# Two modulated layers: gated linear attention, gated recurrence, squared-ReLU MLPs

A Trainium2 kernel in Tile, and a series of changes to it. Each change is traced through the code, then its result is given.

Weights are streamed by DMA into raw slots, split into a high and a low F32R part by `split` or `both`, and multiplied on the tensor engine as three products per pair. From the first `outproj` on, PSUM tiles come from the tags `mm` (six slots) and `aux` (two slots) of pool `ps2`, each tile one 2 KiB bank. The second layer's MLP, `smlp`, computes each hidden block by seven half-size products, `p1` to `p7`, whose partial sums lie in `e`, `g` and the SBUF tiles `z`. The results are squared after a ReLU, split into `f` tiles, and summed over 16 blocks into five accumulators `acc[t]`, once for each half of the output columns. Tile derives the waits from tile accesses and slot reuse.

## The inputs

The reference program's inputs, by name, type and shape:

~~~text
x_prompt: float32 [1, 128, 1024]
x_sample: float32 [1, 512, 1024]
c: float32 [1, 1024]
state_gla: float32 [1, 1, 2, 4, 64, 128]
state_rglru: float32 [1, 1, 2, 1024]
c_ctx: float32 [1024]
mod_w: float32 [2, 1024, 6144]
mod_b: float32 [2, 6144]
norm_g: float32 [2, 4, 1024]
mlp_w1: float32 [2, 1024, 4096]
mlp_b1: float32 [2, 4096]
mlp_w2: float32 [2, 4096, 1024]
mlp_b2: float32 [2, 1024]
ev_w_in: float32 [1, 1024, 2592]
ev_w_out: float32 [1, 1024, 1024]
sgu_ln_g: float32 [1, 512]
sgu_ln_b: float32 [1, 512]
sgu_ws: float32 [1, 4, 128, 128]
sgu_bs: float32 [1, 4, 128]
gla_gate_w2: float32 [1, 2, 16, 256]
gla_gate_b: float32 [1, 2, 256]
gla_norm_g: float32 [1, 512]
rg_w_in: float32 [1, 1024, 2048]
rg_conv_w: float32 [1, 4, 1024]
rg_conv_b: float32 [1, 1024]
rg_wa: float32 [1, 2, 16, 64, 64]
rg_ba: float32 [1, 2, 1024]
rg_wx: float32 [1, 2, 16, 64, 64]
rg_bx: float32 [1, 2, 1024]
rg_L: float32 [1, 2, 1024]
rg_w_out: float32 [1, 1024, 1024]
~~~

## The kernel

This version passes the check below. Parts that the changes do not touch are left out, as marked.

~~~python
from contextlib import ExitStack
import numpy as np
import concourse.bass as bass
import concourse.bacc as bacc
import concourse.tile as tile
from concourse import mybir
from concourse.bass_utils import run_bass_kernel_spmd
F32 = mybir.dt.float32
F32R = mybir.dt.float32r
BF16 = mybir.dt.bfloat16
I32 = mybir.dt.int32
U8 = mybir.dt.uint8
AF = mybir.ActivationFunctionType
OP = mybir.AluOpType
AX = mybir.AxisListType
PSUM = bass.MemoryType.PSUM
DRAM = bass.MemoryType.DRAM
P = 128
D = 1024
KD = 8
T = 640
NS = 512
NT = 5
GR = ((0, 384), (384, 256))
HT = T // 2
EPS = 1e-6
NG = 0
MB = NG + 64
B1 = MB + 96
GB = B1 + 64
GN = GB + 4
CW = GN + 4
CB = CW + 32
BA = CB + 8
BX = BA + 16
LM = BX + 16
RS = LM + 16
LG = RS + 16
LB = LG + 4
NCOL = LB + 4
SQRT = "sqrt_and_others"
SILU = "silu_and_others"
GELU = "gelu_apprx_tanh_and_others"
LNEXP = "natural_log_exp_and_others"
EXPTANH = "exp_and_others"
SIGM = "sigmoid_and_others"
RG_STEPS = tuple((s[0], int(s[1])) for s in
                 "k0 x6 g1 c2 k1 x7 b0 b1 o0 b2 g2 c3 k2 b3 o1 b4 b5 o2 b6 g3 e0 b7 h0 h1 h2 y0 k3 o3 h3".split())
RG_ORDER = (("g", 0),) + tuple(s for s in RG_STEPS if s[0] in "xbg")
def halves(x):
    return x.rearrange("p (a b) -> p a b", a=2)
def toks(t):
    return slice(t * P, (t + 1) * P)
class Pair:
    def __init__(self, a, b):
        self.parts = a, b
    def __getitem__(self, i):
        return self.parts[i[1]][i[0], i[2]]
class Net:
# ... lines 60 to 85 left out
    def pool(self, name, es=None, bufs=1, side=None):
        return (es or self.es).enter_context(
            self.tc.tile_pool(name=name, bufs=bufs, reuse_waits="tile", side=side))
    def psum_pool(self, name, es, mm, aux):
        self.ps = es.enter_context(self.tc.tile_pool(name=name, bufs=1, space=PSUM, reuse_waits="tile"))
        self.nmm, self.naux = mm, aux
    def mm(self):
        return self.ps.tile([P, 512], F32, name="mm", tag="mm", bufs=self.nmm)
    def aux(self):
        return self.ps.tile([P, 512], F32, name="aux", tag="aux", bufs=self.naux)
    def raw(self):
        slot = self.rfree.pop(0)
        self.rfree.append(slot)
        return self.raw_tile(slot)
    def raw_tile(self, slot):
        pool, tag = slot
        return self.views[slot] if pool is None else pool.tile([P, D], F32, name="raw", tag=tag, bufs=1)
    def hold(self):
        slot = self.rfree.pop(0)
        r = self.raw_tile(slot)
        self.rheld[id(r)] = r, slot
        return r
    def drop(self, *rs):
        for r in rs:
            slot = self.rheld.pop(id(r))[1]
            if slot not in self.rgone:
                self.rfree.append(slot)
    def lend(self, name, ap, n):
        slots = [(None, f"{name}{i}") for i in range(n)]
        for i, slot in enumerate(slots):
            self.views[slot] = ap[:, i * D:(i + 1) * D]
        self.rfree.extend(slots)
        return slots
    def give_back(self, slots):
        self.rgone |= set(slots)
        self.rfree = [x for x in self.rfree if x not in slots]
    def unused(self, slots):
        assert not [x for _, x in self.rheld.values() if x in slots]
    def col(self, i, n=1):
        return self.cols[:, i:i + n]
    def tact(self, tset, *args, **kw):
        nc, tc = self.nc, self.tc
        if tset != self.tabset:
            with ExitStack() as es:
                if self.tab is not None:
                    es.enter_context(tc.issue_after(self.tab.ins))
                self.tab = nc.scalar.preload_act_table_set(tset)
# ... lines 133 to 135 left out
    def add_slots(self, cls, pool, n, tag=None):
        have = sum(1 for x in self.where.values() if x[1] is pool)
        free = self.slots.setdefault(cls, [])
        have += sum(1 for x in free if x[0] is pool)
        free.extend((pool, f"{tag or cls}{i}") for i in range(have, n))
    def load(self, src):
        r = self.raw()
        self.nc.sync.dma_start(r, src)
        return r
    def prep(self, upto=None):
        nc = self.nc
        while self.nprep < len(self.plan):
# ... lines 148 to 150 left out
            if not free:
                assert upto is None or i > upto, (i, cls)
                return
            pool, tag = free.pop(0)
            if pool is self.rw:
                w = self.rws[tag]
            else:
                w = pool.tile([P, 2, D], F32R, name="w", tag=tag)
            if isinstance(src, tuple):
# ... lines 160 to 165 left out
                try:
                    self.begun.pop(i)[0].send(w)
                except StopIteration:
                    pass
            elif i in self.ready:
                nc.gpsimd.dma_start(w, src)
            else:
                r = self.early.pop(0) if self.early else self.load(src)
                self.split(w[:, 0, :], w[:, 1, :], r)
            self.tiles[i] = w
            self.where[i] = (cls, pool, tag)
            self.nprep += 1
    def begin(self, i):
        if i in self.begun:
            return True
        f, n = self.plan[i][0]
        if len(self.rfree) < n:
            return False
        g = f()
        next(g)
        self.begun[i] = [g, False]
        return True
    def middle(self, i):
        b = self.begun.get(i)
        if b and not b[1]:
            b[1] = True
            next(b[0])
    def retire(self, pool):
        for cls, free in self.slots.items():
            self.slots[cls] = [x for x in free if x[0] is not pool]
        for i, (cls, pl, tag) in self.where.items():
            if pl is pool:
                self.where[i] = (cls, None, None)
    def slab(self, i):
        self.prep(i)
        return self.tiles[i]
    def done(self, *idx):
        for i in idx:
            cls, pool, tag = self.where.pop(i)
            del self.tiles[i]
            if pool is not None:
                self.slots[cls].append((pool, tag))
        self.prep()
    def split(self, d1, d2, x):
        return self.nc.scalar.copy(d1, x), self.nc.vector.tensor_tensor(d2, x, d1.bitcast(F32), OP.subtract)
    def mm3(self, ps, w1, w2, x1, x2, start, stop):
        nc = self.nc
        nc.tensor.matmul(ps, w1, x1, start=start, stop=False)
        nc.tensor.matmul(ps, w1, x2, start=False, stop=False)
        nc.tensor.matmul(ps, w2, x1, start=False, stop=stop)
    def proj_k(self, ps, w, k, s, n):
        kc = slice(k * P, (k + 1) * P)
        self.mm3(ps, w[:, 0, kc], w[:, 1, kc], self.h1[:, k, s:s + n], self.h2[:, k, s:s + n], k == 0, k == KD - 1)
# ... lines 219 to 227 left out
    def proj_group(self, i, g, use, a):
        s, n = g
        w, ps = self.slab(i), self.mm()[:, :n]
        for k in range(KD):
            self.proj_k(ps, w, k, s, n)
        use(a, s, n, ps)
    def proj_groups(self, i0, n, use, then=None, gr=GR):
        for a in range(n):
            self.proj_group(i0 + a, gr[0], use, a)
        for a in range(n):
            self.proj_group(i0 + a, gr[1], use, a)
            self.done(i0 + a)
            if then:
                then(a)
    def mod_tile(self, l, j):
        nc = self.nc
        r = self.raw()
        nc.sync.dma_start(r, self.A["modw"][l * 48 + j])
        for c in range(2):
            nc.vector.scalar_tensor_tensor(self.junk, r, 1.0, self.cond[:, c, :], op0=OP.mult, op1=OP.mult,
                                           accum_out=self.modacc[:, l * 48 + j, c:c + 1])
    def mod_fin(self, l, part, k0=0, n=KD, acc=None):
        nc = self.nc
        j = l * 48 + part * 8 + k0
# ... lines 252 to 268 left out
        def fin():
            last()
            self.mod_fin(l, part)
# ... lines 272 to 275 left out
    def tick(self, n=1):
        for _ in range(n):
# ... lines 278 to 282 left out
            if self.ahead and self.ticks >= 16 and self.ticks % 9 in (7, 8, 0):
                src, dst = self.ahead.pop(0)
                w = self.stage.tile([P, 2, D], F32R, name="w", tag="w")
                self.split(w[:, 0, :], w[:, 1, :], self.load(src))
                self.nc.sync.dma_start(dst, w.bitcast(F32))
    def put_rows(self, key, v):
        nc = self.nc
        ps = self.aux()
        nc.tensor.transpose(ps[:2 * KD, :P], v.rearrange("p k c -> p (k c)"), self.ident)
        r = self.small.tile([2 * KD, P], F32, name="gr", tag="gr", bufs=1)
        nc.scalar.copy(r, ps[:2 * KD, :P])
        g = self.grows[key] = self.dram.tile([KD, 2, P], F32, name="rows")
        nc.sync.dma_start(g.rearrange("k c q -> (k c) q"), r)
    def get_rows(self, key, dst):
        g = self.grows[key].rearrange("k c q -> c k q")
        for c in range(2):
            self.nc.sync.dma_start(dst[c].rearrange("p (k q) -> p k q", k=KD),
                                   g[c:c + 1, :, :].to_broadcast([P, KD, P]))
    def gate_rows(self, wp, l, part):
        grow = wp.tile([P, 2, D], F32, name="grow", tag="grow", bufs=1)
        grow = [grow[:, c, :] for c in range(2)]
        self.get_rows((l, part), grow)
        return grow
    def rstd(self, ss, n, w=1):
        nc = self.nc
        sd = self.small.tile([P, w], F32, name="sd", tag=f"sd{w}")
        rs = self.small.tile([P, w], F32, name="rs", tag=f"rs{w}")
        self.tact(SQRT, sd, ss, AF.Sqrt, bias=self.epsc, scale=1.0 / n)
        nc.vector.reciprocal(rs, sd)
        return rs
    def sumsq(self, x, scr):
        ss = self.small.tile([P, 1], F32, name="ss", tag="ss")
        self.nc.scalar.activation(scr, x, AF.Square, accum_out=ss)
        return ss
    def transposed(self, xn):
        for q in range(2):
            ps = self.aux()
            for i in range(4):
                k = q * 4 + i
                self.nc.tensor.transpose(ps[:, i * P:(i + 1) * P], xn[:, k * P:(k + 1) * P], self.ident)
            yield q, ps
    def chain(self, t, y, scr, x, grow, wp, nxt):
        nc = self.nc
        c = 0 if t < 4 else 1
        ss = self.small.tile([P, 3], F32, name="ss2", tag="ss2")
        for h in range(2):
            nc.scalar.activation(self.ajunk[:, :512], y[h], AF.Square, accum_out=ss[:, h:h + 1])
            nc.vector.tensor_tensor(scr[:, h, :], y[h], grow[c][:, h * 512:(h + 1) * 512], OP.mult)
        nc.vector.tensor_tensor(ss[:, 2:3], ss[:, 0:1], ss[:, 1:2], OP.add)
        rs = self.rstd(ss[:, 2:3], D)
        s2 = scr.rearrange("p a b -> p (a b)")
        if nxt is None:
            dst = self.A["y_sample"][t * P:(t + 1) * P, :] if t < 4 else self.A["y_prompt"]
            for h in range(2):
                hc = slice(h * 512, (h + 1) * 512)
                nc.vector.scalar_tensor_tensor(x[:, hc], scr[:, h, :], rs, x[:, hc], op0=OP.mult, op1=OP.add)
                nc.sync.dma_start(dst[:, hc], x[:, hc])
            return
        nc.vector.scalar_tensor_tensor(x, s2, rs, x, op0=OP.mult, op1=OP.add)
        if self.hraw is not None:
            nc.sync.dma_start(self.xd[t], x)
        l, part = nxt
        rs = self.rstd(self.sumsq(x, self.ajunk), D)
        nc.scalar.activation(s2, x, AF.Copy, scale=rs)
        if self.hraw is None:
            h = wp.tile([P, KD, P], F32, name="hf", tag="hf", bufs=2)
        else:
            h = None
        for q, ps in self.transposed(s2):
            for i in range(4):
                k = q * 4 + i
                sc = self.modv[:, l * 6 + part + 1, k, c:c + 1]
                sh = self.modv[:, l * 6 + part, k, c:c + 1]
                pi = ps[:, i * P:(i + 1) * P]
                hk = self.hraw[q][:, i, toks(t)] if h is None else h[:, k, :]
                if i < 2:
                    nc.vector.tensor_scalar(hk, pi, sc, sh, op0=OP.mult, op1=OP.add)
                else:
                    nc.scalar.activation(hk, pi, AF.Identity, bias=sh, scale=sc)
        if self.hraw is None:
            self.split(self.h1[:, :, toks(t)], self.h2[:, :, toks(t)], h)
        elif t * P < HT:
            tk = slice(t * P, min(t * P + P, HT))
            for a, hr in enumerate(self.hraw):
                ks = slice(4 * a, 4 * a + 4)
                self.gate = self.split(self.h1[:, ks, tk], self.h2[:, ks, tk], hr[:, :, tk])
    def start(self):
# ... lines 370 to 381 left out
        rtab = n0.tile([8, 512], F32, name="rtab")
        nc.sync.dma_start(rtab, A["rtab"])
        rsel = n0.tile([8, 512], F32, name="rsel")
        nc.sync.dma_start(rsel, A["rsel"])
        ccol = c.tile([P, KD, 2], F32, name="ccol")
        nc.sync.dma_start(ccol, A["ccol"])
        xs = [n0.tile([P, D], F32, name=f"x0{t}") for t in range(NT)]
        nc.sync.dma_start(xs[0], A["xs"][toks(0), :])
        ctab = n0.tile([P, 512], F32, name="ctab")
        nc.sync.dma_start(ctab, A["ctab"])
        self.ident = c.tile([P, P], F32, name="ident")
# ... lines 393 to 395 left out
        self.cols = c.tile([P, NCOL], F32, name="cols")
        nc.sync.dma_start(self.cols, A["cols"])
        self.epsc = c.tile([P, 1], F32, name="epsc")
        nc.vector.memset(self.epsc, EPS)
        self.onec = c.tile([P, 1], F32, name="onec")
        nc.vector.memset(self.onec, 1.0)
        self.modacc = c.tile([P, 96, 2], F32, name="modacc")
        self.modv = c.tile([P, 12, KD, 2], F32, name="modv")
        self.rgc = c.tile([P, 64], F32, name="rgc")
        self.ajunk = c.tile([P, D], BF16, name="ajunk")
        self.h1 = self.ht.tile([P, KD, T], F32R, name="h1", tag="h1")
        self.h2 = self.ht.tile([P, KD, T], F32R, name="h2", tag="h2")
        self.cond = cp.tile([P, 2, D], F32, name="cond")
        self.junk = cp.tile([P, D], BF16, name="junk")
        self.lrw = n0.tile([P, KD, 2, 32], F32R, name="lrw")
        self.add_slots("b", self.slabp, 3)
        cpad = n0.tile([P, KD, 32], F32, name="cpad")
# ... lines 413 to 415 left out
        csel = n0.tile([P, 2], F32, name="csel")
        nc.vector.tensor_reduce(csel, self.ident.rearrange("p (j q) -> p q j", j=4)[:, 0:2, :], AX.X, OP.add)
        xn = n0.tile([P, KD, T], F32, name="xnT")
        mods = []
        def modload(k):
            a = n0.tile([P, KD, 2 * P], F32, name="m01", tag="m01", bufs=5)
            nc.sync.dma_start(a, A["mod01"][k])
            mods.append(a)
# ... lines 424 to 428 left out
        def part_a(k):
            ps = self.aux()[:, :2 * P]
            for kk in range(KD):
                j = kk % 4
                nc.tensor.matmul(ps[32 * j:32 * j + 32, :], cpad[:, kk, :], mods[k][:, kk, :], start=kk < 4,
                                 stop=kk >= 4, tile_position=(0, 32 * j))
            rows[k] = n0.tile([P, 2 * P], F32, name="mrow", tag="mrow", bufs=4)
            nc.scalar.copy(rows[k], ps)
# ... lines 437 to 447 left out
        def norm_a(t):
            x = xs[t]
            if t < 4:
                nc.vector.tensor_tensor(x[:, 0:512], x[:, 0:512], prow[t], OP.add)
                nc.vector.tensor_tensor(x[:, 512:], x[:, 512:], ctab, OP.add)
            sd = self.small.tile([P, 1], F32, name="sd", tag="sd1")
            self.tact(SQRT, sd, self.sumsq(x, self.ajunk), AF.Sqrt, bias=self.epsc, scale=1.0 / D)
            sds.append(sd)
        def norm_b(t):
            x = xs[t]
            rs = self.small.tile([P, 1], F32, name="rs", tag="rs1")
# ... lines 459 to 470 left out
        lraw = n0.tile([P, KD, 32], F32, name="lraw")
# ... lines 472 to 501 left out
    def even(self):
# ... lines 503 to 527 left out
        sg = ma.tile([P, 4, T], F32, name="sg")
        sv = ma.tile([P, 4, T], F32, name="sv")
        gw = ma.tile([64, 4, P], F32, name="gw")
        nc.sync.dma_start(gw, A["gw"])
        cmask = ma.tile([P, T], BF16, name="cmask")
        nc.vector.memset(cmask, 1.0)
        nc.vector.memset(cmask.rearrange("p (c i) -> p c i", i=64)[:, :, 0:1], 0.0)
        amask = ma.tile([P, 512], U8, name="amask")
# ... lines 536 to 538 left out
        wst = ma.tile([P, 512], F32, name="wst")
        nc.sync.dma_start(wst, A["wst"])
        attm = []
        for i in range(2):
            a = mb.tile([P, 512], F32, name=f"attm{i}")
# ... lines 544 to 546 left out
        for d in range(2):
            a = mb.tile([P, 2, T], F32, name=f"qe{d}")
# ... lines 549 to 551 left out
            a = mb.tile([P, NT, 2, P], F32, name=f"kdt{d}")
# ... lines 553 to 555 left out
        vv = mb.tile([P, NT, 512], F32, name="vv")
        def qk():
            return [ep.tile([P, T], F32, name=n, tag=n) for n in ("q", "k")]
        scales = (0.125, 1.0)
        lr = ep.tile([64, T], F32, name="lr")
# ... lines 561 to 583 left out
        def vvals(t, ps):
            nc.scalar.copy(vv[:, t, :], ps)
            if t in (1,2):
                kds.pop(0)()
# ... lines 588 to 615 left out
        brow = lp.tile([P, 512], F32, name="brow")
        nc.sync.dma_start(brow, A["bs"].to_broadcast([P, 512]))
        ones = lp.tile([P, P], F32, name="ones")
# ... lines 619 to 626 left out
        vst = self.small.tile([P, 3, NT], F32, name="vst", tag="vst", bufs=1)
        def vgate(t, ps):
            vg = lp.tile([P, 512], F32, name="vg", tag=f"vg{t}")
# ... lines 630 to 655 left out
        for m in range(4):
            ut = up.tile([P, T], F32, name="ut", tag="ut", bufs=2)
# ... lines 658 to 670 left out
    def gla_loga(self, p, ep, lr, gw):
        nc = self.nc
        tmp = []
        for d in range(2):
            gb = self.col(GB + d * 2 + p)
            t1 = ep.tile([P, T], F32, name="t1", tag="t1")
            la = ep.tile([P, T], F32, name="la", tag=f"la{d}")
# ... lines 678 to 688 left out
    def gla_gates(self, tmp, mb, ep, q, k, cmask, qe, kdt):
        nc = self.nc
        out = []
        for d in range(2):
            la = tmp[d]
            b = ep.tile([P, T], F32, name="b", tag="t1")
            kx = mb.tile([P, T], F32, name="ke", tag="ke", bufs=2)
# ... lines 696 to 701 left out
            dec = mb.tile([P, 10], F32, name="dec", tag="dec", bufs=2)
# ... lines 703 to 725 left out
    def gla_out(self, p, ma, mb, amask, attm, qe, kdt, vv, pre):
        nc, A = self.nc, self.A
        S = []
        ke = [x[0] for x in pre]
        for d in range(2):
            dec = pre[d][1]
            sx = mb.tile([P, 10, P], F32, name="S", tag="S", bufs=2)
            fin = mb.tile([P, P], F32, name="fin", tag="fin", bufs=1)
# ... lines 734 to 756 left out
        self.on = on = ma.tile([P, NT, 256], F32, name="on", tag="on")
        self.oss = oss = self.small.tile([P, NT, 2], F32, name="oss", tag="oss", bufs=2)
        for t in range(NT):
# ... lines 760 to 765 left out
            at = mb.tile([P, 256], F32, name="at", tag="at", bufs=2)
# ... lines 767 to 796 left out
    def decay_consts(self, mp):
        nc = self.nc
        y = mp.tile([P, 16], F32, name="spy")
        e = mp.tile([P, 16], F32, name="spe")
        s = mp.tile([P, 16], F32, name="sps")
        s2 = mp.tile([P, 16], F32, name="sps2")
        acc = mp.tile([P, 16], F32, name="spa")
# ... lines 804 to 820 left out
    def odd(self, i0):
# ... lines 822 to 824 left out
        self.B = B = [mp.tile([P, T], F32, name=f"B{m}") for m in range(KD)]
        self.fin = fin = mp.tile([P, 16], F32, name="rfin")
        fo = mp.tile([16, P], F32, name="rfo")
# ... lines 828 to 832 left out
        def then(m):
            if m in (1, 3):
                self.rg_conv(m // 2)
            if m == 2:
                self.rg_gates(0, self.slab(gi[0]))
                self.done(gi[0])
# ... lines 839 to 842 left out
        for kind, m in RG_STEPS:
# ... lines 844 to 848 left out
            elif kind == "e":
                lo = self.rw.tile([P, D], F32R, name="wlo", tag="xc")
# ... lines 851 to 868 left out
    def conv_out(self, mi):
        return self.xc[:, mi, :], halves(self.xp[:, mi * 2 * T:(mi + 1) * 2 * T])
# ... lines 871 to 884 left out
    def rg_gates(self, pi, w):
        nc = self.nc
        for mi, m in enumerate((2 * pi, 2 * pi + 1)):
            xc, xp = self.conv_out(mi)
            self.R[m] = self.rr.tile([P, 2, T], F32, name="r", tag=f"r{m % 4}")
            self.I[m] = (self.ri if m % 3 < 2 else self.ra).tile([P, 2, T], F32, name="i", tag=f"i{m % 3}")
# ... lines 891 to 902 left out
    def rg_back(self, pi):
        nc = self.nc
        ms = (2 * pi, 2 * pi + 1)
        R, I, A_ = self.R, self.I, {}
        for m in ms:
            A_[m] = self.ra.tile([P, 2, T], F32, name="a", tag="a", bufs=3)
# ... lines 909 to 918 left out
        for m in ms:
# ... lines 920 to 933 left out
            H = R[m][:, 0, :]
            nc.vector.tensor_tensor(H, H, R[m][:, 1, :], OP.add)
    def rg_out(self, pi):
        ms = (2 * pi, 2 * pi + 1)
        for m in ms:
            self.tact(GELU, self.B[m], self.B[m], AF.Gelu_apprx_tanh)
        for m in ms:
            self.nc.vector.tensor_tensor(self.B[m], self.B[m], self.R[m][:, 0, :], OP.mult)
    def outproj(self, i0, order, l, xs, early=0):
        nc = self.nc
        pss = {}
        def part(t, pairs):
            if t not in pss:
                pss[t] = [self.mm(), self.mm()]
            for h in range(2):
                for kp in pairs:
                    w = self.slab(i0 + order.index((h, kp)))
                    for kk in range(2):
                        k = 2 * kp + kk
                        wc = slice(kk * 512, kk * 512 + 512)
                        self.mm3(pss[t][h], self.h1[:, k, toks(t)], self.h2[:, k, toks(t)],
                                 w[:, 0, wc], w[:, 1, wc], kp == ks[0] and kk == 0, kp == ks[-1] and kk == 1)
                    if t == 3:
                        j = i0 + order.index((h, kp))
                        if self.where[j][0] == "e":
                            self.where[j] = (None, None, None)
                        self.done(j)
        ks = [kp for h, kp in order if h == 0]
        if early:
            for t in (0, 1, 2):
                part(t, ks[:early])
        wp, nxt, es = yield
        op = self.pool("o2", es)
        self.add_slots("e", op, 3)
        self.prep()
        grow = self.gate_rows(wp, l, 2)
        for t in (0, 1, 2, 4, 3):
            part(t, ks[early:] if t in pss else ks)
            scr = op.tile([P, 2, 512], F32, name="scr", tag="scr", bufs=3 if l else 2)
            self.chain(t, pss[t], scr, xs[t], grow, wp, nxt)
        del self.slots["e"]
        es.close()
        yield
    def mlp(self, l, i0, xs, wp, nxt):
        nc = self.nc
        es = ExitStack()
        yp = self.pool("y", es)
        fs = {}
        ys = [yp.tile([P, 2, 512], F32, name=f"y{t}") for t in range(NT)]
        b2 = wp.tile([P, 2, D], F32, name="grow", tag="grow", bufs=1)
        nc.sync.dma_start(b2[:, 0, :], self.A["b2"][l:l + 1, :].to_broadcast([P, D]))
        b2row = b2[:, 0, :].rearrange("p (a b) -> p a b", a=2)
        def act(m, s, n, ps):
            if m not in fs:
                fi = (m + 2) % 6
                fs[m] = yp.tile([P, 2, T], F32R, name="f", tag=f"f{fi}")
            r = yp.tile([P, GR[0][1]], F32, name="r", tag="r", bufs=2)[:, :n]
# ... lines 991 to 1001 left out
        def hgroup(q):
# ... lines 1003 to 1009 left out
            for m in ms:
                self.proj(i, lambda sl, ps: act(m, sl.start, HT, ps))
                self.tick()
                i += 1
            state["i"] = i
        def ytile(q, t):
            for h in range(2):
                ps = self.mm()
                hc = slice(h * 512, (h + 1) * 512)
                for a in range(4):
                    f, w = fs[4 * q + a], self.slab(state["i"] + a)
# ... lines 1021 to 1023 left out
        def ygroup(q):
            for t in range(NT):
                ytile(q, t)
                if t == NT - 1:
                    self.done(*range(state["i"], state["i"] + 4))
                self.tick()
            state["i"] += 4
# ... lines 1031 to 1034 left out
        if nxt:
            self.tick(len(self.bg))
            self.put()
            self.side.close()
            self.ext = self.pool("ext", self.side, side="right")
            self.add_slots("b", self.ext, 2)
# ... lines 1041 to 1045 left out
        for a in range(4):
            self.proj_group(i + a, GR[0], act, 28 + a)
        for kind, a in (("h", 0), ("h", 1), ("y", 0), ("y", 1), ("y", 2), ("h", 2), ("h", 3), ("y", 3), ("y", 4)):
            if kind == "h":
                self.proj_group(i + a, GR[1], act, 28 + a)
                self.done(i + a)
# ... lines 1052 to 1054 left out
        self.done(*range(i + 4, i + 8))
        es.close()
    NP = 16
    ZORDER = (15, 14, 13, 12, 5, 4, 3, 11, 10, 9, 8, 7, 6, 2, 1, 0)
    NE = 10
    NU = 4
    XORDER = (4, 5, 6, 7, 8, 9, 0, 1, 2, 3, 10, 11, 12, 13, 14, 15)
    def smlp_plan(self, l):
        nc, W1, W2 = self.nc, self.A["w1"][l], self.A["w2"][l]
        NP, NE = self.NP, self.NE
        pl, idx = self.plan, {}
        lo, hi = slice(0, 512), slice(512, D)
        held = {}
        def load(t, c, src):
            nc.sync.dma_start(t[:, c], src)
        def add(key, n, f, *args, cls="b"):
            idx[key] = len(pl)
            pl.append(((lambda: f(*args), n), cls))
        def both(w, t):
            nc.scalar.copy(w[:, 0, :], t)
            self.last = nc.vector.tensor_tensor(w[:, 1, :], t, w[:, 0, :].bitcast(F32), OP.subtract)
        def plus(out, a, b):
            with self.tc.issue_after(self.last.ins):
                nc.vector.tensor_tensor(out, a, b, OP.add)
        def one(*loads, keep=None, late=False):
            t = self.hold()
            for c, src in loads:
                load(t, c, src)
            if keep:
                held[keep] = t
            yield
            w = yield
            with ExitStack() as es:
                if late:
                    es.enter_context(self.tc.high_priority(offset=-150))
                    for ins in self.gate:
                        es.enter_context(self.tc.issue_after(ins.ins))
                both(w, t)
            if not keep:
                self.drop(t)
        def u1(p):
            t = self.hold()
            load(t, slice(0, D), W1[2 * p + 1])
            if p % 2 == 0:
                held["v", p // 2] = self.hold()
            if p < NE:
                held["e", p] = self.hold()
                load(held["e", p], slice(0, D), W1[2 * p])
            v, e = held["v", p // 2][:, (lo, hi)[p % 2]], held.pop(("e", p))
            yield
            plus(v, t[:, lo], t[:, hi])
# ... lines 1106 to 1109 left out
            self.drop(t, e)
        def v1(j):
            yield
            w = yield
            t = held.pop(("v", j))
            both(w, t)
            self.drop(t)
        def x1(p):
            if p % 2 == 0:
                held["x", p // 2] = self.hold()
                for i, c in enumerate((lo, hi)):
                    load(held["x", p // 2], c, W1[2 * (p + i) + 1][:, lo])
            t, x = self.hold(), held["x", p // 2]
            load(t, lo, W1[2 * p][:, lo])
            load(t, hi, W1[2 * p + 1][:, hi])
            yield
            plus(t[:, lo], t[:, lo], x[:, (lo, hi)[p % 2]])
# ... lines 1127 to 1129 left out
        def y(p, c):
            return one(*(((lo, hi)[i], W2[2 * p + i][:, c]) for i in range(2)))
        for p in range(NE):
            add(("e", p), 1, lambda q: one((slice(0, D), W1[2 * q]), late=q > 0), p)
        for i, p in enumerate(self.XORDER):
            add(("u", p), 1 + (p % 2 == 0) + (p < NE), u1, p)
            for q in self.XORDER[i + 1:i + 2]:
                if q >= NE:
                    add(("e", q), 1, lambda q: one((slice(0, D), W1[2 * q]), keep=("e", q)), q)
            if p % 2 == 0:
                add(("v", p // 2), 0, v1, p // 2)
        for p in range(NP + 2):
            if p < NP:
                add(("x", p), 2 - p % 2, x1, p)
            if p > 1:
                add(("y0", p - 2), 1, y, p - 2, lo)
        for p in range(NP):
            add(("y1", p), 1, y, p, hi)
        return idx
    @staticmethod
    def quarter(t, a, b):
        return t[:, 4 * a:4 * a + 4, b * HT:(b + 1) * HT]
    def smlp(self, l, idx):
        nc, NP, NE, NU = self.nc, self.NP, self.NE, self.NU
        es = ExitStack()
        zp = self.pool("z", es)
        z = {p: (self.hr if p < 3 else zp).tile([P, 2, T], F32, name=f"z{p}", tag=f"z{p}") for p in self.ZORDER}
        def zq(p, i, j):
            return z[p][:, i, j * HT:(j + 1) * HT]
        def zflat(p):
            return z[p].rearrange("p a b -> p (a b)")[:, :D]
        def B(a, b):
            return self.hraw[a][:, :, b * HT:(b + 1) * HT]
        def mm(ps, w, x, start, stop):
            nc.tensor.matmul(ps, w, x, start=start, stop=stop, skip_group_check=True)
        def prod(ps, key, half, x, start, stop):
            w = self.slab(idx[key])
            for kk in range(4):
                c = slice(half * 512 + kk * P, half * 512 + kk * P + P)
                x1, x2 = (h[:, kk, :] for h in x)
                mm(ps, w[:, 0, c], x1, start and kk == 0, False)
                mm(ps, w[:, 0, c], x2, False, False)
                mm(ps, w[:, 1, c], x1, False, stop and kk == 3)
        def done(*keys):
            self.done(*(idx[k] for k in keys))
        def bias(p, i):
            c = B1 + l * 32 + 2 * p + i
            return self.col(c)
        def relu2(p, i, j, src=None):
            q = zq(p, i, j)
            nc.scalar.activation(q, q if src is None else src, AF.Relu, bias=bias(p, i), scale=-1.0 if i else 1.0)
            nc.scalar.activation(q, q, AF.Square)
        def tt(out, a, b, o=OP.add):
            return nc.vector.tensor_tensor(out, a, b, o)
        def neg(out, a, b):
            nc.vector.scalar_tensor_tensor(out, a, -1.0, b, op0=OP.mult, op1=OP.subtract)
        def place(a, b):
            return [self.quarter(h, a, b) for h in (self.h1, self.h2)]
        def op(x, src):
            self.split(*x, src)
            return x
        b11, b21 = place(0, 0), place(1, 0)
        e, g, acc, f, lent = {}, {}, {}, {}, {}
        def p1(p):
            self.unused(lent.get(p, ()))
            e[p] = self.mm()[:, :HT]
            prod(e[p], ("e", p), 0, b11, True, False)
            nc.scalar.copy(zq(p, 0, p < NU), e[p])
        def p2(p):
            ps = e[p] if p < NU else self.aux()[:, :HT]
            prod(ps, ("e", p), 1, b21, p >= NU, True)
            done(("e", p))
            if p < NU:
                relu2(p, 0, 0, ps)
            else:
                tt(zq(p, 0, 0), ps, zq(p, 0, 0))
                relu2(p, 0, 0)
        for p in range(NE):
            p1(p)
            if p > 1:
                p2(p - 2)
            if p == 1:
                tt(B(0, 1), B(1, 1), B(0, 1), OP.subtract)
                neg(B(0, 0), B(0, 1), B(0, 0))
                t2 = op(place(1, 1), B(0, 0))
                b22 = op(place(0, 1), B(1, 1))
                t1r = z[NP - 1].rearrange("p a (b c) -> p (a b) c", c=HT)
                neg(t1r, B(0, 0), B(1, 1))
                neg(B(0, 0), B(0, 0), B(1, 0))
                t1 = self.hr.tile([P, 2, 4, HT], F32R, name="t1", tag="hraw1")
                t1 = op([t1[:, 0], t1[:, 1]], t1r)
                lent.update((q, self.lend(f"z{l}{q}", zflat(q), 1)) for q in (14, 13, 12, 11))
        p2(NE - 2)
        p2(NE - 1)
        def p6(p):
            if p < NU:
                e[p] = self.mm()[:, :HT]
            prod(e[p], ("u", p), 0, t2, p < NU, False)
            if p < NU:
                tt(zq(p, 1, 0), e[p], zq(p, 0, 1))
            else:
                nc.scalar.copy(zq(p, 1, 0), e[p])
        def p5(p):
            prod(e[p], ("v", p // 2), p % 2, t1, False, False)
            if p % 2:
                done(("v", p // 2))
            if p < NU:
                tt(zq(p, 1, 1), e[p], zq(p, 0, 1))
            else:
                nc.scalar.copy(zq(p, 1, 1), e[p])
        def p3(p):
            prod(e[p], ("u", p), 1, b22, False, True)
            done(("u", p))
            if p < NU:
                tt(zq(p, 0, 1), e[p], zq(p, 0, 1))
                relu2(p, 0, 1)
            else:
                relu2(p, 0, 1, e[p])
            del e[p]
        def p7(p):
            g[p] = self.aux()[:, :HT]
            prod(g[p], ("x", p), 0, t3, True, False)
            tt(zq(p, 1, 1), g[p], zq(p, 1, 1))
            relu2(p, 1, 1)
        def p4(p):
            prod(g[p], ("x", p), 1, t4, False, True)
            done(("x", p))
            tt(zq(p, 1, 0), g.pop(p), zq(p, 1, 0))
            relu2(p, 1, 0)
        xo = self.XORDER
        for i, p in enumerate(xo):
            a, b = xo[max(i - 1, 0)], xo[max(i - 2, 0)]
            if i + 1 < NE:
                order = ((p6, p), (p5, a), (p3, b))[:i + 1]
            elif i + 1 == NE:
                order = (p6, p), (p5, a), (p1, i + 1), (p3, b), (p5, p), (p2, i + 1), (p3, a)
            elif i + 1 < NP:
                order = (p6, p), (p1, i + 1), (p3, a), (p5, p), (p2, i + 1)
            else:
                t3 = op(place(0, 0), B(0, 1))
                t4 = op(place(1, 0), B(0, 0))
                order = (p6, p), (p3, a), (p7, 0), (p5, p), (p7, 1), (p3, p)
            for fn, q in order:
                fn(q)
            if i >= 4 and i + 5 in lent:
                self.give_back(lent[i + 5])
        def fsplit(p, tiles):
            for i in range(2):
                f[2 * p + i] = tiles[i]
                self.split(tiles[i][:, 0, :], tiles[i][:, 1, :], z[p][:, i, :])
        def ymm(p, key, t):
            w = self.slab(idx[key, p])
            if p == 0:
                acc[t] = self.mm()
            for i in range(2):
                c = slice(i * 512, i * 512 + 512)
                x1, x2 = (f[2 * p + i][:, k, toks(t)] for k in range(2))
                mm(acc[t], x1, w[:, 0, c], p == 0 and i == 0, False)
                mm(acc[t], x2, w[:, 0, c], False, False)
                mm(acc[t], x1, w[:, 1, c], False, p == NP - 1 and i == 1)
        for p in range(NP + 2):
            if 1 < p < NP:
                p7(p)
            if p == NP:
                row = self.hold()
                nc.sync.dma_start(row, self.A["b2"][l:l + 1, :].to_broadcast([P, D]))
            if 0 < p <= NP:
                p4(p - 1)
                ft = self.hr.tile([P, 2, 2, T], F32R, name="f", tag=f"hraw{p % 2}")
# ... lines 1299 to 1303 left out
        ys = self.hr.tile([P, NT, 512], F32, name="ys", tag="hraw1")
        for t in range(NT):
            tt(ys[:, t, :], acc[t], row[:, :512])
        h1, h2 = (self.ht.tile([P, 4, 2, T], F32R, name="f", tag=f"h{i + 1}") for i in range(2))
        fp = [h[:, i] for h in (h1, h2) for i in range(4)]
        def fs(p):
            fsplit(p, [fp[(2 * p + i) % 8] for i in range(2)])
        x, grow = {}, [zflat(c) for c in range(2)]
        for p in range(NP - 4):
            if p == 0:
                for q in range(4):
                    fs(q)
            elif p < NP - 3:
                fs(p + 3)
            for t in range(NT):
                ymm(p, "y1", t)
            done(("y1", p))
            if p == NP - 6:
                self.get_rows((l, 5), grow)
                for t in range(NT):
                    x[t] = zflat(2 + t)
                    nc.sync.dma_start(x[t], self.xd[t])
        for t in range(NT):
            for p in range(NP - 4, NP):
                if t == 0 and p == NP - 4:
                    fs(NP - 1)
                ymm(p, "y1", t)
                if t == NT - 1:
                    done(("y1", p))
            yh = zflat(9 + t % 2)[:, :512]
            tt(yh, acc[t], row[:, 512:])
            self.chain(t, [ys[:, t, :], yh], zflat(7 + t % 2).rearrange("p (a b) -> p a b", a=2), x[t], grow, None, None)
        self.drop(row)
        es.close()
    def run(self):
        nc, A = self.nc, self.A
        self.dram = self.es.enter_context(self.tc.tile_pool(name="dram", bufs=1, space=DRAM))
        fm, tm = A["evin_fm"], A["evin_tm"]
        pl = self.plan
        def add(aps, cls="b"):
            i = len(pl)
            pl.extend((a, cls) for a in aps)
            return i
# ... lines 1347 to 1352 left out
        for l in range(2):
            if l == 1:
                rf, rg = A["rgin"], A["rggate"]
                i_odd = add([rf[m] for m in range(6)])
                for kind, m in RG_ORDER:
                    d = self.dram.tile([P, 2, D], F32, name="ws")
                    self.ahead.append((rg[m] if kind == "g" else rf[m + 8 * (kind == "b")], d))
                    self.ready.add(add([d]))
                ro = [(h, kp) for h in range(2) for kp in range(3)] + [(0, 3), (1, 3)]
                i_rgout = len(pl)
                pl.extend((A["rgout"][h * 4 + kp], c) for (h, kp), c in zip(ro, "bbbbbeee"))
            if l == 1:
                mlp_i.append(self.smlp_plan(l))
                break
            W1, W2 = A["w1"][l], A["w2"][l]
            mlp_i.append(add([W1[a] for a in range(4)]))
            for q in range(8):
                if q < 6:
                    add([W1[4 * (q + 1) + a] for a in range(4)])
                if q == 7:
                    add([W1[28 + a] for a in range(4)])
                add([W2[4 * q + a] for a in range(4)])
        ev = self.even()
        next(ev)
        xes = ExitStack()
        xp = self.pool("x", xes)
        es = ExitStack()
        wp = self.pool("w0", es)
        oes = ExitStack()
        op = self.pool("o", oes)
        self.add_slots("e", op, 3)
        self.prep()
        xs = []
        for t in range(NT):
            x = xp.tile([P, D], F32, name=f"x{t}")
            if t < 4:
                tmp = wp.tile([P, D], F32, name="pos", tag="hf", bufs=2)
# ... lines 1390 to 1392 left out
            else:
                nc.sync.dma_start(x, A["xp"])
            xs.append(x)
        next(ev)
        self.pes = ExitStack()
        self.psum_pool("ps2", self.pes, 6, 2)
        out = self.outproj(i_evout, eo, 0, xs)
        next(out)
        out.send((wp, (0, 3), oes))
        for l, part in ((0, 5), (1, 1), (1, 0), (1, 2), (1, 4), (1, 3), (1, 5)):
            self.queue_mod(l, part)
        self.mlp(0, mlp_i[0], xs, wp, (1, 0))
        es.close()
        res = ExitStack()
        self.rw = self.pool("m1w", res)
        self.xp = self.rw.tile([P, 3 * D], F32R, name="xp")
        self.xc = self.rw.tile([P, 2, T], F32, name="xc", tag="xc")
# ... lines 1410 to 1415 left out
        next(odd, None)
        res2 = ExitStack()
        hr = self.pool("hr", res2, side="right")
        self.hr = hr
        self.hraw = [hr.tile([P, 4, T], F32, name="hraw", tag=f"hraw{a}") for a in range(2)]
        self.xd = [self.dram.tile([P, D], F32, name="xd") for _ in range(NT)]
        self.rfree.append((hr, "raw3"))
        out.send((wp, (1, 3), ExitStack()))
        self.retire(self.rw)
        res.close()
        xes.close()
        self.smlp(1, mlp_i[1])
        res2.close()
        self.pes.close()
def _cols(a):
    return np.ascontiguousarray(a).reshape(-1, P).T
def _fm(w):
    n = w.shape[1] // P
    return np.ascontiguousarray(w.reshape(KD, P, n, P).transpose(2, 1, 0, 3)).reshape(n, P, D)
def _tm(w):
    return np.ascontiguousarray(w.reshape(4, 2, P, 512).transpose(0, 2, 1, 3)).reshape(4, P, D)
def _layout(I):
# ... lines 1438 to 1445 left out
    cc = np.tile(np.arange(64, dtype=f), NS // 64)
# ... lines 1447 to 1465 left out
    def outw(w):
        return np.concatenate([_tm(w[:, :512]), _tm(w[:, 512:])], 0)
# ... lines 1468 to 1474 left out
    for m in range(KD):
        for d in range(2):
            for h in range(2):
                hs = slice(64 * h, 64 * h + 64)
                gate[m // 2, hs, m % 2, d * 2, hs] = wa[d, 2 * m + h]
                gate[m // 2, hs, m % 2, d * 2 + 1, hs] = wx[d, 2 * m + h]
# ... lines 1481 to 1496 left out
_OUTS = {"y_prompt": (P, D), "y_sample": (NS, D), "nsgla": (2, 2, P, P), "nsrg": (16, P)}
def build(nc, tc, A):
    with ExitStack() as es:
        Net(tc, es, A).run()
def kernel(**inputs):
# ... lines 1502 to 1504 left out
    for k, v in arrays.items():
        feed["in_" + k] = v
        A[k] = nc.dram_tensor("in_" + k, v.shape, mybir.dt.from_np(v.dtype), kind="ExternalInput").ap()
    for k, s in _OUTS.items():
        A[k] = nc.dram_tensor("out_" + k, s, F32, kind="ExternalOutput").ap()
# ... lines 1510 to 1515 left out
~~~

## The check

Each version is built for the chip and then run in the instruction-level simulator with its race detector on. The run must end, and the outputs must be finite and agree with the reference within bounds. A version can fail by a data race (a PSUM bank conflict among them), a semaphore race, a deadlock, NaN or inf, wrong values, a read of memory that it has not written, or a refusal by the build. The simulator fills memory that was never written with NaN and refuses most reads of bytes that still belong to an earlier tile. Tile gives a tile its slot at its first write; tiles of one tag take their slots in the order in which the code first writes them, while other ready work may be reordered; a deadlock over slots is found when the kernel is built.

## Change 1, to the kernel above

~~~diff
--- before.py
+++ after.py
@@ -1240,14 +1240,14 @@
         def p3(p):
             prod(e[p], ("u", p), 1, b22, False, True)
             done(("u", p))
-            if p < NU:
+            if p < NE:
                 tt(zq(p, 0, 1), e[p], zq(p, 0, 1))
                 relu2(p, 0, 1)
             else:
                 relu2(p, 0, 1, e[p])
             del e[p]
         def p7(p):
-            g[p] = self.aux()[:, :HT]
+            g[p] = self.mm()[:, :HT]
             prod(g[p], ("x", p), 0, t3, True, False)
             tt(zq(p, 1, 1), g[p], zq(p, 1, 1))
             relu2(p, 1, 1)
~~~

The change makes `p3` add `zq(p, 0, 1)` for every `p < NE` instead of `p < NU`, and takes the `g[p]` tile in `p7` from `mm` instead of `aux`. Two things are to be checked: whether `zq(p, 0, 1)` holds, for each `p` from `NU` to `NE - 1`, a product that `e[p]` lacks, and whether the six `mm` slots serve `g` beside the five `acc` tiles.

`p1` parks its product by `nc.scalar.copy(zq(p, 0, p < NU), e[p])`. With `NU = 4` that is `zq(p, 0, 1)` for blocks 0 to 3 and `zq(p, 0, 0)` for blocks 4 to 9. Of `z[p]`, `p2` writes only `zq(p, 0, 0)`, and `p6` and `p5` write row 1. For blocks 4 to 9, `p6` passes `p < NU`, which is false, as its start flag, so it adds onto the `e[p]` that `p1` opened. That `e[p]` lacks no product.

`XORDER` begins 4, 5, 6, so `p3(4)` is the first `p3`, called at `i` = 2. It now executes `tt(zq(p, 0, 1), e[p], zq(p, 0, 1))` on columns 320 to 639 of row 0 of `z4`. No earlier line writes that half, so the read meets bytes left by an earlier tile. On the chip the stale values would enter the sum.

In `mm`, five `acc` tiles leave one slot for `g`. `p4(p - 1)` finishes the placed `g[p - 1]` without needing `g[p]`, so this place holds and does not decide.

Verdict: it reads memory that it has not written, or goes out of bounds.

Result: the version read memory that it had not written, or went out of bounds.

~~~text
RuntimeError: Attempt to read data for sbuf tensor z4_8848 (id: 765) accessed memory that's potentially conflicting with
  - xp_6824 (line 1408, 
~~~

## Change 2, to the kernel above

~~~diff
--- before.py
+++ after.py
@@ -1131,13 +1131,13 @@
             return one(*(((lo, hi)[i], W2[2 * p + i][:, c]) for i in range(2)))
         for p in range(NE):
             add(("e", p), 1, lambda q: one((slice(0, D), W1[2 * q]), late=q > 0), p)
-        for i, p in enumerate(self.XORDER):
+        for p in range(NP):
             add(("u", p), 1 + (p % 2 == 0) + (p < NE), u1, p)
-            for q in self.XORDER[i + 1:i + 2]:
-                if q >= NE:
-                    add(("e", q), 1, lambda q: one((slice(0, D), W1[2 * q]), keep=("e", q)), q)
-            if p % 2 == 0:
-                add(("v", p // 2), 0, v1, p // 2)
+            if NE <= p + 1 < NP:
+                add(("e", p + 1), 1, lambda q: one((slice(0, D), W1[2 * q]), keep=("e", q)), p + 1)
+            if p % 2:
+                continue
+            add(("v", p // 2), 0, v1, p // 2)
         for p in range(NP + 2):
             if p < NP:
                 add(("x", p), 2 - p % 2, x1, p)
@@ -1150,7 +1150,7 @@
     def quarter(t, a, b):
         return t[:, 4 * a:4 * a + 4, b * HT:(b + 1) * HT]
     def smlp(self, l, idx):
-        nc, NP, NE, NU = self.nc, self.NP, self.NE, self.NU
+        nc, NP, NE = self.nc, self.NP, self.NE
         es = ExitStack()
         zp = self.pool("z", es)
         z = {p: (self.hr if p < 3 else zp).tile([P, 2, T], F32, name=f"z{p}", tag=f"z{p}") for p in self.ZORDER}
@@ -1194,12 +1194,12 @@
             self.unused(lent.get(p, ()))
             e[p] = self.mm()[:, :HT]
             prod(e[p], ("e", p), 0, b11, True, False)
-            nc.scalar.copy(zq(p, 0, p < NU), e[p])
+            nc.scalar.copy(zq(p, 0, p < NE), e[p])
         def p2(p):
-            ps = e[p] if p < NU else self.aux()[:, :HT]
-            prod(ps, ("e", p), 1, b21, p >= NU, True)
+            ps = e[p] if p < NE else self.aux()[:, :HT]
+            prod(ps, ("e", p), 1, b21, p >= NE, True)
             done(("e", p))
-            if p < NU:
+            if p < NE:
                 relu2(p, 0, 0, ps)
             else:
                 tt(zq(p, 0, 0), ps, zq(p, 0, 0))
@@ -1218,14 +1218,15 @@
                 neg(B(0, 0), B(0, 0), B(1, 0))
                 t1 = self.hr.tile([P, 2, 4, HT], F32R, name="t1", tag="hraw1")
                 t1 = op([t1[:, 0], t1[:, 1]], t1r)
-                lent.update((q, self.lend(f"z{l}{q}", zflat(q), 1)) for q in (14, 13, 12, 11))
         p2(NE - 2)
         p2(NE - 1)
+        self.swap_psum(3, 5)
+        lent.update((p, self.lend(f"z{l}{p}", zflat(p), 1)) for p in (14, 13, 12, 11))
         def p6(p):
-            if p < NU:
+            if p < NE:
                 e[p] = self.mm()[:, :HT]
-            prod(e[p], ("u", p), 0, t2, p < NU, False)
-            if p < NU:
+            prod(e[p], ("u", p), 0, t2, p < NE, False)
+            if p < NE:
                 tt(zq(p, 1, 0), e[p], zq(p, 0, 1))
             else:
                 nc.scalar.copy(zq(p, 1, 0), e[p])
@@ -1233,21 +1234,21 @@
             prod(e[p], ("v", p // 2), p % 2, t1, False, False)
             if p % 2:
                 done(("v", p // 2))
-            if p < NU:
+            if p < NE:
                 tt(zq(p, 1, 1), e[p], zq(p, 0, 1))
             else:
                 nc.scalar.copy(zq(p, 1, 1), e[p])
         def p3(p):
             prod(e[p], ("u", p), 1, b22, False, True)
             done(("u", p))
-            if p < NU:
+            if p < NE:
                 tt(zq(p, 0, 1), e[p], zq(p, 0, 1))
                 relu2(p, 0, 1)
             else:
                 relu2(p, 0, 1, e[p])
             del e[p]
         def p7(p):
-            g[p] = self.aux()[:, :HT]
+            g[p] = self.mm()[:, :HT]
             prod(g[p], ("x", p), 0, t3, True, False)
             tt(zq(p, 1, 1), g[p], zq(p, 1, 1))
             relu2(p, 1, 1)
@@ -1256,23 +1257,22 @@
             done(("x", p))
             tt(zq(p, 1, 0), g.pop(p), zq(p, 1, 0))
             relu2(p, 1, 0)
-        xo = self.XORDER
-        for i, p in enumerate(xo):
-            a, b = xo[max(i - 1, 0)], xo[max(i - 2, 0)]
-            if i + 1 < NE:
-                order = ((p6, p), (p5, a), (p3, b))[:i + 1]
-            elif i + 1 == NE:
-                order = (p6, p), (p5, a), (p1, i + 1), (p3, b), (p5, p), (p2, i + 1), (p3, a)
-            elif i + 1 < NP:
-                order = (p6, p), (p1, i + 1), (p3, a), (p5, p), (p2, i + 1)
+        for p in range(NP):
+            if p + 1 < NE:
+                order = (p6, p), (p5, p - 1), (p3, p - 2)
+            elif p + 1 == NE:
+                order = (p6, p), (p5, p - 1), (p1, p + 1), (p3, p - 2), (p5, p), (p2, p + 1), (p3, p - 1)
+            elif p + 1 < NP:
+                order = (p6, p), (p1, p + 1), (p3, p - 1), (p5, p), (p2, p + 1)
             else:
                 t3 = op(place(0, 0), B(0, 1))
                 t4 = op(place(1, 0), B(0, 0))
-                order = (p6, p), (p3, a), (p7, 0), (p5, p), (p7, 1), (p3, p)
+                order = (p6, p), (p3, p - 1), (p7, 0), (p5, p), (p7, 1), (p3, p)
             for fn, q in order:
-                fn(q)
-            if i >= 4 and i + 5 in lent:
-                self.give_back(lent[i + 5])
+                if 0 <= q < NP:
+                    fn(q)
+            if p >= 4 and p + 5 in lent:
+                self.give_back(lent[p + 5])
         def fsplit(p, tiles):
             for i in range(2):
                 f[2 * p + i] = tiles[i]
@@ -1280,7 +1280,7 @@
         def ymm(p, key, t):
             w = self.slab(idx[key, p])
             if p == 0:
-                acc[t] = self.mm()
+                acc[t] = self.aux()
             for i in range(2):
                 c = slice(i * 512, i * 512 + 512)
                 x1, x2 = (f[2 * p + i][:, k, toks(t)] for k in range(2))
@@ -1335,6 +1335,10 @@
             self.chain(t, [ys[:, t, :], yh], zflat(7 + t % 2).rearrange("p (a b) -> p a b", a=2), x[t], grow, None, None)
         self.drop(row)
         es.close()
+    def swap_psum(self, mm=8, aux=0):
+        self.pes.close()
+        self.pes = ExitStack()
+        self.psum_pool("ps3", self.pes, mm, aux)
     def run(self):
         nc, A = self.nc, self.A
         self.dram = self.es.enter_context(self.tc.tile_pool(name="dram", bufs=1, space=DRAM))
~~~

The change runs the hidden blocks in plain order, parks the `e` product in `z` for all `p < NE`, lends `z` tiles later, and calls `swap_psum(3, 5)`, with `acc` in `aux` and `g` in `mm`. Two things are to be checked: whether three `mm` and five `aux` slots serve all live `e`, `g` and `acc` tiles, and whether `zq(p, 0, 1)` keeps the `p1` product until `p3` reads it.

`swap_psum(3, 5)` stands after `p2(NE - 1)`, when `relu2` has read every `e[p]` of the first phase. The PSUM page of the Trainium skill gives eight 2 KiB banks, and 3 + 5 one-bank tiles fill them. In the block loop `p6(p)` opens `e[p]` beside `e[p - 1]` and `e[p - 2]`, which makes three. At `p` = 9, `p1(10)` is a fourth beside `e[7]`, `e[8]` and `e[9]`. It waits for `p3(7)`, whose products write the placed `e[7]` from `("u", 7)` and `b22` and need nothing of `e[10]`. From `p` = 10 on, three are open. At the end `e[15]`, `g[0]` and `g[1]` fit, and later only `g[p - 1]` and `g[p]`. `aux` serves `p2(10)` to `p2(15)`, each read at once by `tt`, and then five `acc` tiles in each pass, the second five after `tt` has read the first.

`p1` writes `zq(p, 0, 1)` for `p < 10`, and `p2` writes the disjoint `zq(p, 0, 0)`. `p6` and `p5` only read the parked half, and `p3` reads it before overwriting it. The lent tiles are `z` 11 to 14 and `t1r` is `z[15]`, so none of them touches blocks 0 to 9.

Verdict: it passes the check.

Result: the version passed the check.

## Change 3, to the kernel above

~~~diff
--- before.py
+++ after.py
@@ -88,11 +88,19 @@
             self.tc.tile_pool(name=name, bufs=bufs, reuse_waits="tile", side=side))
     def psum_pool(self, name, es, mm, aux):
         self.ps = es.enter_context(self.tc.tile_pool(name=name, bufs=1, space=PSUM, reuse_waits="tile"))
-        self.nmm, self.naux = mm, aux
+        self.nmm, self.naux, self.banks = mm, aux, None
+    def share(self, mm, aux):
+        self.banks = dict(mm=list(mm), aux=list(aux))
+    def bank(self, kind):
+        if self.banks is None:
+            return self.ps.tile([P, 512], F32, name=kind, tag=kind, bufs=self.nmm if kind == "mm" else self.naux)
+        b = self.banks[kind].pop(0)
+        self.banks[kind].append(b)
+        return self.ps.tile([P, 512], F32, name=kind, tag=f"bank{b}")
     def mm(self):
-        return self.ps.tile([P, 512], F32, name="mm", tag="mm", bufs=self.nmm)
+        return self.bank("mm")
     def aux(self):
-        return self.ps.tile([P, 512], F32, name="aux", tag="aux", bufs=self.naux)
+        return self.bank("aux")
     def raw(self):
         slot = self.rfree.pop(0)
         self.rfree.append(slot)
@@ -1247,7 +1255,7 @@
                 relu2(p, 0, 1, e[p])
             del e[p]
         def p7(p):
-            g[p] = self.aux()[:, :HT]
+            g[p] = self.mm()[:, :HT]
             prod(g[p], ("x", p), 0, t3, True, False)
             tt(zq(p, 1, 1), g[p], zq(p, 1, 1))
             relu2(p, 1, 1)
@@ -1262,6 +1270,7 @@
             if i + 1 < NE:
                 order = ((p6, p), (p5, a), (p3, b))[:i + 1]
             elif i + 1 == NE:
+                self.share((self.banks["mm"][:3]), self.banks["mm"][3:] + self.banks["aux"])
                 order = (p6, p), (p5, a), (p1, i + 1), (p3, b), (p5, p), (p2, i + 1), (p3, a)
             elif i + 1 < NP:
                 order = (p6, p), (p1, i + 1), (p3, a), (p5, p), (p2, i + 1)
@@ -1280,7 +1289,7 @@
         def ymm(p, key, t):
             w = self.slab(idx[key, p])
             if p == 0:
-                acc[t] = self.mm()
+                acc[t] = self.aux()
             for i in range(2):
                 c = slice(i * 512, i * 512 + 512)
                 x1, x2 = (f[2 * p + i][:, k, toks(t)] for k in range(2))
@@ -1396,6 +1405,7 @@
         next(ev)
         self.pes = ExitStack()
         self.psum_pool("ps2", self.pes, 6, 2)
+        self.share(range(6), range(6, 8))
         out = self.outproj(i_evout, eo, 0, xs)
         next(out)
         out.send((wp, (0, 3), oes))
~~~

The change gives every PSUM bank of `ps2` its own tag, handed out in rotation by `bank`, and regroups them with `share` in `smlp` into three `mm` and five `aux` banks, moving `g` and `acc` accordingly. Two things are to be checked: whether each tile's rotated bank is released without waiting on that tile, before and after regrouping, and whether five `aux` banks keep the `acc` tiles apart from other users.

`bank` pops one fixed bank per tile, and each `bank{b}` tag has one slot, so a tile must wait for the tile six `mm` calls earlier even while other banks are free. In `mlp` for layer 0 the plan lists `W1` 4 to 7 ahead of `W2` 0 to 3, so hidden blocks 4 to 7 precede `ygroup(0)`. In `act`, block 6 has `fi = (m + 2) % 6` = 2, the tag of block 0, and `ytile(0, t)` reads `fs[0]` for all five `t`.

Each `act` call from `hgroup(1)` covers `HT` of `T` columns, so block 6 takes both `r` slots (`bufs=2`) and keeps them until its `f` has a slot. Block 7's `act` then has no `r`, and its projections keep their banks. `ygroup(0)` calls `mm` ten times in a ring of six, so one `ytile` must get a bank of block 7. That bank waits for `r`, `r` for `f2`, `f2` for `fs[0]`, and `fs[0]` for that `ytile`. The circle is closed.

The five `aux` banks would hold five `acc` tiles, but `smlp` comes after this circle.

Verdict: it deadlocks.

Result: the version deadlocked.

~~~text
DeadlockException: Deadlock detected!
Tile f_3323 (needed by I-3327, InstTensorCopy from kernel.py::218) is waiting for a slot of tag 'f2' of pool 'y' (bufs=1); all of that tag's slots are held by f_2903.
Tile r_3394 (needed by I-3395, InstActivation from kernel.py::999) is waiting for a slot of tag 'r' (without tag= or offset=, a tile's tag is its name) of pool 'y' (bufs=2); all of that tag's slots are held by r_3324, r_3359.
Tile mm_3504 (needed by I-3505, InstMatmult from kernel.py::221) is waiting for a slot of tag 'bank0' of pool 'ps2' (bufs=1); all of that tag's slots are held by mm_3368.
Tile mm_3518 (needed by I-3519, InstMatmult from kernel.py::221) is waiting for a slot of tag 'bank1' of pool 'ps2' (bufs=1); all of that tag's slots are held by mm_3399.
[cut]
~~~

## Change 4, to the kernel above

~~~diff
--- before.py
+++ after.py
@@ -1247,7 +1247,7 @@
                 relu2(p, 0, 1, e[p])
             del e[p]
         def p7(p):
-            g[p] = self.aux()[:, :HT]
+            g[p] = self.mm()[:, :HT]
             prod(g[p], ("x", p), 0, t3, True, False)
             tt(zq(p, 1, 1), g[p], zq(p, 1, 1))
             relu2(p, 1, 1)
~~~

The change takes the `g[p]` tile in `p7` from the `mm` tag instead of the `aux` tag. Two things are to be checked: whether the six `mm` slots can serve the five open `acc` tiles together with successive `g` tiles without a circular wait, and whether the `e` tiles still open at `p7(0)` and `p7(1)` are released independently of those `g` tiles.

`self.psum_pool("ps2", self.pes, 6, 2)` gives `mm` six slots. `ymm` keeps five `acc` tiles open through a pass, which leaves one slot for `g`. Trip `p` of the block loop calls `p7(p)` before `p4(p - 1)`, so in code order `g[p]` is opened while `g[p - 1]` is still held. `p4(p - 1)` opens no PSUM tile: its products write the placed `g[p - 1]` from slab `("x", p - 1)` and `t4`, and its `tt` then reads that tile. None of these needs `g[p]` or an `acc` tile, so they run while `p7(p)` waits, and the sixth slot passes from each `g` to the next. Block 15 therefore reaches every `acc[t]`, and no circle forms.

At `i` = 15 the order is `(p6, p), (p3, a), (p7, 0), (p5, p), (p7, 1), (p3, p)`, with `a` = 14. At most `e[14]`, `e[15]`, `g[0]` and `g[1]` are open, four of six slots. `p3(14)` and `p3(15)` close the two `e` tiles using `("u", p)`, `b22` and `zq`. `p5(15)` uses `t1`. No step that frees an `e` tile reads a `g`.

Verdict: it passes the check.

Result: the version passed the check.
